# 256-token model: differential, latent and mixed attention, expert layers, gated MLP

A Trainium2 kernel in Tile, and a series of changes to it. Each change is traced through the code, then its result is given.

The kernel keeps the residual `x` in SBUF as one tile of two 128-token halves and runs attention blocks, two routed expert layers and a gated MLP over it. Weights stream through sixteen 2048-column regions: `Regions.fill` issues the SP loads in the order of a fixed plan, and `done` hands a region back after its readers. In `moe`, sixteen groups of four experts are handled with 32 slots per expert: a one-hot matrix gathers tokens into slots, TensorE runs the gate, up and down products, and a second product scatters the result back into `x`. Experts with more than 32 tokens go through `tc.If` blocks and a `tc.For_i` loop that use the separate overflow tiles. The scheduler orders the engines by tile accesses and gives each tile a slot of its tag at its first write.

## The inputs

The reference program's inputs, by name, type and shape:

~~~text
x: float32 [1, 256, 1024]
attn_norm: float32 [2, 1024]
ffn_norm: float32 [2, 1024]
diff_w_in: float32 [1, 1024, 3072]
diff_q_norm: float32 [1, 64]
diff_k_norm: float32 [1, 64]
diff_lambda_q1: float32 [1, 64]
diff_lambda_k1: float32 [1, 64]
diff_lambda_q2: float32 [1, 64]
diff_lambda_k2: float32 [1, 64]
diff_subln: float32 [1, 128]
diff_w_out: float32 [1, 1024, 1024]
mla_w_a: float32 [1, 1024, 704]
mla_q_a_norm: float32 [1, 384]
mla_kv_a_norm: float32 [1, 256]
mla_w_qb: float32 [1, 384, 1536]
mla_w_kvb: float32 [1, 256, 2048]
mla_q_norm: float32 [1, 192]
mla_k_norm: float32 [1, 192]
mla_w_out: float32 [1, 1024, 1024]
moe_w_group: float32 [2, 1024, 8]
moe_b_group: float32 [2, 8]
moe_w_expert: float32 [2, 1024, 64]
moe_b_expert: float32 [2, 64]
moe_w_gate: float32 [2, 64, 1024, 256]
moe_w_up: float32 [2, 64, 1024, 256]
moe_w_down: float32 [2, 64, 256, 1024]
c_2: float32 [1, 1024]
w_ada_2: float32 [1024, 6144]
b_ada_2: float32 [6144]
g_attn_2: float32 [1024]
w_in_2: float32 [1024, 2312]
b_f_2: float32 [8]
sinks_2: float32 [8]
w_out_2: float32 [1024, 1024]
g_mlp_2: float32 [1024]
w_up_2: float32 [1024, 5632]
conv_w_2: float32 [3, 5632]
conv_b_2: float32 [5632]
w_down_2: float32 [2816, 1024]
g_final_2: float32 [1024]
~~~

## The kernel

This version passes the check below. Parts that the changes do not touch are left out, as marked.

~~~python
import math
from contextlib import ExitStack
import concourse.bass as bass
import concourse.tile as tile
from concourse import mybir
from concourse.bass import ds, ts
from concourse._compat import with_exitstack
F32 = mybir.dt.float32
F32R = mybir.dt.float32r
I32 = mybir.dt.int32
AF = mybir.ActivationFunctionType
ALU = mybir.AluOpType
AX = mybir.AxisListType
ET = mybir.EngineType
PSUM = bass.MemoryType.PSUM
P = 128
T = 2
D = 1024
KD = 8
EPS = 1e-6
NEG = -1e30
BIG = 1000.0
CAP = 32
REGIONS = 16
FF2 = 2816
NFF = 22
D_IN = 2312
C_ID, C_MASK, C_ROPE, C_US, C_UI, C_IOTA, C_DIST, C_N = 0, 128, 512, 768, 896, 1024, 1064, 1448
ROWS = (("attn_norm", 16), ("ffn_norm", 16), ("g_attn_2", 8), ("g_mlp_2", 8), ("c_2", 8), ("diff_subln", 1),
        ("mla_q_a_norm", 3), ("mla_kv_a_norm", 2), ("mla_q_nope", 1), ("mla_k_nope", 1))
BCS = (("lq1", 64), ("lk1", 64), ("lq2", 64), ("lk2", 64), ("dq", 64), ("dk", 64), ("mq", 64), ("mk", 64),
       ("rb0", 72), ("rb1", 72), ("bf", 8), ("sinks", 8))
def offsets(table):
    o, n = {}, 0
    for name, k in table:
        o[name] = n
        n += k
    return o, n
VR, NROWS = offsets(ROWS)
BC, NBC = offsets(BCS)
def dram(ap, offset, dims):
    return bass.AP(tensor=ap.tensor, offset=ap.offset + offset, ap=dims)
def view(t, shape):
    v = t[:, :math.prod(shape)]
    if len(shape) == 2:
        v = v.rearrange("p (a b) -> p a b", a=shape[0])
    elif len(shape) == 3:
        v = v.rearrange("p (a b c) -> p a b c", a=shape[0], b=shape[1])
    elif len(shape) == 4:
        v = v.rearrange("p (a b c d) -> p a b c d", a=shape[0], b=shape[1], c=shape[2])
    return v
class Regions:
    def __init__(self, nc, pool, plan):
        self.nc, self.pool, self.plan = nc, pool, plan
        self.pos = {key: i for i, (key, _, _) in enumerate(plan)}
        assert len(self.pos) == len(plan)
        self.free = list(range(REGIONS))
        self.keep = 0
        self.spare, self.turn = [], 0
        self.loaded = self.finished = 0
        self.tiles = {}
    def _tile(self, i, dt):
        return self.pool.tile([P, 2048], dt, tag=f"R{i}", name=f"R{i}")
    def take(self, shape, dt=F32):
        i = self.free.pop(0)
        self.keep = max(0, self.keep - 1)
        return view(self._tile(i, dt), shape), i
    def give(self, *ids):
        self.free.extend(ids)
        self.fill()
    def pieces(self, n):
        if n:
            self.spare = [self.free.pop(0) for _ in range(n)]
            self.keep = max(0, self.keep - n)
        else:
            ids, self.spare = self.spare, []
            self.give(*ids)
    def pair(self):
        n = len(self.spare)
        self.turn = (self.turn + 1) % (n + 2)
        return self._tile(self.spare[self.turn], F32R) if self.turn < n else None
    def want(self, n):
        self.keep = n
        self.fill()
    def fill(self):
        while self.loaded < len(self.plan) and len(self.free) > self.keep:
            key, shape, src = self.plan[self.loaded]
            i = self.free.pop(0)
            v = view(self._tile(i, F32), shape)
            if len(src) == 1:
                self.nc.sync.dma_start(v, src[0])
            else:
                for sub, s in src:
                    self.nc.sync.dma_start(v[sub], s)
            self.tiles[key] = (v, i)
            self.loaded += 1
    def get(self, key):
        return self.tiles[key][0]
    def done(self, *keys):
        for key in keys:
            assert self.pos[key] == self.finished, (key, self.finished)
            self.free.append(self.tiles.pop(key)[1])
            self.finished += 1
        self.fill()
def ada_plan(a, add, parts):
    for s in parts:
        for k in range(8):
            add(("ada", s, k), (2048,), dram(a["w_ada_2"], k * P * 6144 + 2048 * s, [[6144, P], [1, 2048]]))
            yield
    while True:
        yield
def moe_plan(a, add, i):
    E1 = 1024 * 256
    every = slice(None)
    add(("wr", i), (8, 72),
        ((every, every, slice(0, 8)), dram(a["moe_w_group"], i * D * 8, [[8, P], [1024, 8], [1, 8]])),
        ((every, every, slice(8, 72)), dram(a["moe_w_expert"], i * D * 64, [[64, P], [8192, 8], [1, 64]])))
    for g in range(16):
        base = (i * 64 + 4 * g) * E1
        for c in range(4):
            for nm, w in (("g", a["moe_w_gate"]), ("u", a["moe_w_up"])):
                add(("moe", i, g, nm, c), (4, 512), dram(w, base + c * 512, [[2048, P], [E1, 4], [1, 512]]))
        for c in range(4):
            h, k = divmod(c, 2)
            add(("moe", i, g, "d", c), (4, 512),
                dram(a["moe_w_down"], base + k * 1024 + h * 512, [[2048, P], [E1, 4], [1, 512]]))
def make_plan(a, stop):
    plan = []
    def add(key, shape, *src):
        plan.append((key, shape, src))
    def rows(name, w, ncol, k0, nk, c0, nc_):
        add(name, (nk, nc_), dram(w, k0 * P * ncol + c0, [[ncol, P], [P * ncol, nk], [1, nc_]]))
    for hf in range(2):
        for nm, base in (("q", 0), ("k", 1024), ("v", 2048)):
            for kh in range(2):
                rows(("diff", nm, hf, kh), a["diff_w_in"], 3072, 4 * kh, 4, base + 512 * hf, 512)
    ada = ada_plan(a, add, (0,))
    for _ in range(8):
        next(ada)
    for kh in range(4):
        rows(("diff_out", kh), a["diff_w_out"], 1024, 2 * kh, 2, 0, 1024)
    moe_plan(a, add, 0)
    for kh in range(2):
        rows(("mla_a", 0, kh), a["mla_w_a"], 704, 4 * kh, 4, 0, 448)
    rows(("mla_a", 1, 0), a["mla_w_a"], 704, 0, 8, 448, 256)
    for i in range(2):
        rows(("kvb", i), a["mla_w_kvb"], 2048, 0, 2, 1024 * i, 1024)
        for j in range(2):
            rows(("qb", 2 * i + j), a["mla_w_qb"], 1536, 0, 3, 384 * (2 * i + j), 384)
    for kh in range(4):
        rows(("mla_out", kh), a["mla_w_out"], 1024, 2 * kh, 2, 0, 1024)
    moe_plan(a, add, 1)
    w = a["w_in_2"]
    every = slice(None)
    for kh in range(2):
        add(("mix", "kv", kh), (4, 264),
            ((every, every, slice(0, 256)),
             dram(w, 4 * kh * P * D_IN + 512, [[D_IN, P], [P * D_IN, 4], [1, 256]])),
            ((every, every, slice(256, 264)),
             dram(w, 4 * kh * P * D_IN + 2304, [[D_IN, P], [P * D_IN, 4], [1, 8]])))
    ada = ada_plan(a, add, (1, 2))
    for nm, base in (("qa", 0), ("qb", 768), ("kb", 1280), ("vb", 1792)):
        for kh in range(2):
            rows(("mix", nm, kh), w, D_IN, 4 * kh, 4, base, 512)
            next(ada)
            next(ada)
    for kh in range(4):
        rows(("mix_out", kh), a["w_out_2"], 1024, 2 * kh, 2, 0, 1024)
    for i in range(11):
        rows(("up", 0, i), a["w_up_2"], 2 * FF2, 0, 8, 256 * i, 256)
        rows(("up", 1, i), a["w_up_2"], 2 * FF2, 0, 8, FF2 + 256 * i, 256)
        rows(("down", i), a["w_down_2"], 1024, 2 * i, 2, 0, 1024)
    ends = {1: ("diff_out", 3), 2: ("moe", 0, 15, "d", 3), 3: ("mla_out", 3), 4: ("moe", 1, 15, "d", 3),
            5: ("mix_out", 3)}
    if stop in ends:
        last = [i for i, pl in enumerate(plan) if pl[0] == ends[stop]][0]
        plan = plan[:last + 1]
    return plan
def staged(n, *stages):
    for step in range(n + len(stages) - 1):
        for s in reversed(range(len(stages))):
            if stages[s] is not None and 0 <= step - s < n:
                stages[s](step - s)
@with_exitstack
def tile_model(ctx: ExitStack, tc: tile.TileContext, a: dict, out: bass.AP, stop: int = 6):
    nc = tc.nc
    V, S, G, PE = nc.vector, nc.scalar, nc.gpsimd, nc.tensor
    cp = ctx.enter_context(tc.tile_pool(name="cp", bufs=1))
    sp = ctx.enter_context(tc.tile_pool(name="sp", bufs=1))
    rp = ctx.enter_context(tc.tile_pool(name="rp", bufs=1))
    pp = ctx.enter_context(tc.tile_pool(name="pp", bufs=1, space=PSUM))
    ctx.enter_context(tc.manual_schedule(engines={ET.SP}))
    def sb(shape, tag, bufs=1, dt=F32):
        return sp.tile(shape, dt, tag=tag, name=tag, bufs=bufs)
    def t2(shape):
        return view(sp.tile([P, 512], F32, tag="t2", name="t2", bufs=5), shape)
    def t15():
        return sp.tile([P, 384], F32, tag="t15", name="t15", bufs=8)
    def t1(shape, dt=F32):
        return view(sp.tile([P, 256], dt, tag="t1", name="t1", bufs=9), shape)
    def t4(shape, dt=F32):
        return view(sp.tile([P, 1024], dt, tag="t4", name="t4", bufs=4), shape)
    def phase(*shapes):
        room, o, out = sp.tile([P, 1152], F32, tag="phase", name="phase", bufs=1), 0, []
        for shape in shapes:
            out.append(view(room[:, o:], shape))
            o += math.prod(shape)
        assert o <= 1152
        return out
    def junk(shape):
        return view(sp.tile([P, 384], F32, tag="junk", name="junk", bufs=1), shape)
    def mm_ps():
        return pp.tile([P, 512], F32, tag="mm", name="mm", bufs=3)
    def ad_ps():
        return pp.tile([P, 512], F32, tag="ad", name="ad", bufs=1)
    def token_accs():
        return [[mm_ps(), mm_ps()], [mm_ps(), ad_ps()]]
    def sc_ps():
        return pp.tile([P, 512], F32, tag="sc", name="sc", bufs=2)
    def at_ps():
        return pp.tile([P, 512], F32, tag="at", name="at", bufs=2)
    x = cp.tile([P, T, D], F32, tag="x", name="x")
    for t in range(T):
        nc.sync.dma_start(x[:, t, :], dram(a["x"], t * P * D, [[D, P], [1, D]]))
    con = cp.tile([P, C_N], F32, tag="con", name="con")
    S.dma_start(con[:, 0:C_MASK], a["c_pack"][:, 0:C_MASK])
    vrows = t1((P,))
    S.dma_start(vrows[0:NROWS, :], a["p_rows"])
    bcs = cp.tile([P, NBC], F32, tag="bcs", name="bcs")
    ffng = cp.tile([P, 2, 8], F32, tag="ffng", name="ffng")
    reg = Regions(nc, rp, make_plan(a, stop))
    reg.want(REGIONS - 3)
    nc.sync.dma_start(con[:, C_MASK:C_N], a["c_pack"][:, C_MASK:C_N])
    nc.sync.dma_start(bcs, dram(a["p_bc"], 0, [[0, P], [1, NBC]]))
    nc.sync.dma_start(ffng, a["p_ffn"])
    reg.want(9)
    ident = con[:, C_ID:C_ID + P]
    cmask = con[:, C_MASK:C_MASK + 128]
    fmask = con[:, C_MASK + 128:C_MASK + 384]
# ... lines 240 to 244 left out
    def bc(name, n):
        return bcs[:, BC[name]:BC[name] + n]
    one = cp.tile([P, 1], F32, tag="one", name="one")
    V.memset(one, 1.0)
    ones = one.to_broadcast([P, P])
    def exp_log():
        S.preload_act_table_set("natural_log_exp_and_others")
    exp_log()
    pt = at_ps()
    PE.transpose(pt[:, :NROWS], vrows[0:NROWS, :], ident[0:NROWS, 0:NROWS])
    vT = cp.tile([P, NROWS], F32, tag="vT", name="vT")
    V.tensor_copy(vT, pt[:, :NROWS])
    def vcol(nm, n, off=0):
        return vT[:, VR[nm] + off:VR[nm] + off + n]
    def rsqrt(y, u):
        shp = list(y.shape)
        a1 = sp.tile(shp, F32, tag="rs_a", name="rs_a", bufs=4)
        S.activation(a1, u, AF.Ln)
        S.activation(y, a1, AF.Exp, scale=-0.5)
        a2 = sp.tile(shp, F32, tag="rs_b", name="rs_b", bufs=4)
        V.tensor_tensor(a2, y, y, op=ALU.mult)
        V.scalar_tensor_tensor(a2, a2, -0.5, u, op0=ALU.mult, op1=ALU.mult)
        V.scalar_tensor_tensor(y, a2, 1.5, y, op0=ALU.add, op1=ALU.mult)
    def row_norm(tables=False):
        ss = sb([P, T], "ms_ss", 2)
        sq = S.activation(t4((D,)), x[:, 0, :], AF.Square, accum_out=ss[:, 0:1])
        if tables:
            with tc.issue_after(sq.ins):
                exp_log()
        V.tensor_tensor_reduce(out=t4((D,)), in0=x[:, 1, :], in1=x[:, 1, :], scale=1.0, scalar=0.0,
                               op0=ALU.mult, op1=ALU.add, accum_out=ss[:, 1:2])
        u = sb([P, T], "ms_u", 2)
# ... lines 277 to 280 left out
    def split(w):
        shape = tuple(w.shape[1:])
        room = reg.pair()
        if room is None:
            hi, lo = t4(shape, F32R), t4(shape, F32R)
        else:
            hi, lo = view(room[:, 0:1024], shape), view(room[:, 1024:2048], shape)
        S.activation(hi, w, AF.Copy)
        V.tensor_tensor(lo, w, hi.bitcast(F32), op=ALU.subtract)
        return hi, lo
    def split_to(hi, lo, src, scale=None):
        if scale is None:
            S.activation(hi, src, AF.Copy)
            V.tensor_tensor(lo, src, hi.bitcast(F32), op=ALU.subtract)
        else:
            S.activation(hi, src, AF.Copy, scale=scale)
            V.scalar_tensor_tensor(lo, src, scale, hi.bitcast(F32), op0=ALU.mult, op1=ALU.subtract)
    def mm3(acc, lt, rt, start, stop, **kw):
        PE.matmul(acc, lhsT=lt[0], rhs=rt[0], start=start, stop=False, **kw)
        PE.matmul(acc, lhsT=lt[0], rhs=rt[1], start=False, stop=False, **kw)
        PE.matmul(acc, lhsT=lt[1], rhs=rt[0], start=False, stop=stop, **kw)
    cs = cp.tile([P, 8], F32, tag="cs", name="cs")
# ... lines 303 to 307 left out
    modT = cp.tile([P, 6, 8], F32, tag="modT", name="modT")
    garow = cp.tile([P, 512], F32, tag="garow", name="garow")
    class Ada:
        def __init__(self, *parts):
            self.todo = [(s, k) for s in parts for k in range(8)]
# ... lines 313 to 325 left out
        def finish(self, s):
# ... lines 327 to 336 left out
            for j in range(4):
                vec, k0 = 2 * s + j // 2, 4 * (j % 2)
                if vec not in (2, 5):
                    V.tensor_copy(modT[:, vec, k0:k0 + 4], ptv[:, :, j, 0])
    def gate_half(vec, hf):
        j = (0 if vec == 2 else 2) + hf
        pb = at_ps()
        PE.matmul(pb, lhsT=ident[:, 32 * j:32 * j + 1].to_broadcast([P, P]), rhs=garow, start=True, stop=True)
        g = t2((512,))
        S.activation(g, pb, AF.Copy)
        return g
    def transposed(src, evac):
        for kp in range(4):
            pt = at_ps()
            for k2 in range(2):
                for t in range(T):
                    PE.transpose(pt[:, 256 * k2 + 128 * t:256 * k2 + 128 * t + 128], src(t, 2 * kp + k2), ident)
            for k2 in range(2):
                evac(2 * kp + k2, pt[:, ts(k2, 256)])
# ... lines 356 to 358 left out
        def ev(k, ps):
            if shift is None:
                split_to(hi[:, k, :], lo[:, k, :], ps, gain[:, k:k + 1])
            else:
                m = t1((256,))
                V.tensor_scalar(m, ps, gain[:, k:k + 1], shift[:, k:k + 1], op0=ALU.mult, op1=ALU.add)
                split_to(hi[:, k, :], lo[:, k, :], m)
# ... lines 366 to 412 left out
    def rope_tables(rt, gq, gk):
        for i, nm in enumerate((gq, gk)):
            g = bc(nm, 64)
            for t in range(T):
                V.tensor_tensor(rt[:, i, t, 0, :], ropec[:, t, 0, :], g, op=ALU.mult)
                V.tensor_tensor(rt[:, i, t, 1, 0:32], ropec[:, t, 1, 0:32], g[:, 32:64], op=ALU.mult)
                V.tensor_tensor(rt[:, i, t, 1, 32:64], ropec[:, t, 1, 32:64], g[:, 0:32], op=ALU.mult)
    def rope(dst, src, rt, i, t, n):
        ta = t2((n, 64))
        tb = t2((n, 64))
        V.tensor_tensor(ta, src, rt[:, i, t, 0:1, :].to_broadcast([P, n, 64]), op=ALU.mult)
        for hf in range(2):
            V.tensor_tensor(tb[:, :, 32 * hf:32 * hf + 32], src[:, :, 32 - 32 * hf:64 - 32 * hf],
                            rt[:, i, t, 1:2, 32 * hf:32 * hf + 32].to_broadcast([P, n, 32]), op=ALU.mult)
        G.tensor_tensor(dst, ta, tb, op=ALU.add)
    def softmax_scores(ps, dst, m0, m1, maxes):
        V.tensor_tensor_reduce(out=dst[:, 0:128], in0=ps[:, 0:128], in1=m0, scale=1.0, scalar=-3.0e38,
                               op0=ALU.add, op1=ALU.max, accum_out=maxes[0])
        V.tensor_tensor_reduce(out=dst[:, 128:384], in0=ps[:, 128:384], in1=m1, scale=1.0, scalar=-3.0e38,
                               op0=ALU.add, op1=ALU.max, accum_out=maxes[1])
    QT = ((0, slice(0, 128)), (1, slice(128, 384)))
    def probsT(pc):
        pt = at_ps()
        for b in range(3):
            PE.transpose(pt[:, ts(b, P)], pc[:, ts(b, P)], ident)
        pT = t15()
        S.activation(pT, pt[:, 0:384], AF.Copy)
        return pT
# ... lines 441 to 465 left out
    def diff_attention():
# ... lines 467 to 475 left out
        nlam = cp.tile([P, 1], F32, tag="nlam", name="nlam")
# ... lines 477 to 487 left out
        for hf in range(2):
# ... lines 489 to 494 left out
                def ev(t, ps, n_=n_, dst=dst, sums=sums):
                    pv = ps.rearrange("p (g d) -> p g d", g=8)
                    sq = t2((8, 64))
                    S.activation(sq, pv, AF.Square)
                    V.tensor_reduce(sums[:, t, :], sq, axis=AX.X, op=ALU.add)
                    rope(dst[:, t], pv, rt, n_, t, 8)
# ... lines 501 to 515 left out
            def evv(t, ps, v=v):
                S.activation(v[:, t, :], ps, AF.Copy, scale=rs[:, t:t + 1])
# ... lines 518 to 524 left out
            def stage_a(hh, qd=qk["q"][0], kd=kd, qs=qs, nqs=nqs):
                qT = t1((256,))
                kT = t1((256,))
                pt = at_ps()
                for t in range(T):
                    PE.transpose(pt[:, ts(t, P)], qd[:, t, 2 * hh:2 * hh + 2, :].rearrange("p a b -> p (a b)"), ident)
                    PE.transpose(pt[:, 256 + 128 * t:384 + 128 * t],
                                 kd[:, t, 2 * hh:2 * hh + 2, :].rearrange("p a b -> p (a b)"), ident)
                S.activation(qT, pt[:, 0:256], AF.Copy)
                V.tensor_copy(kT, pt[:, 256:512])
                m = sb([P, T, 2], "m", 3)
# ... lines 536 to 559 left out
            def stage_b(hh, v=v):
                pc, l2 = state[hh]
                pT = probsT(pc)
                po = at_ps()
                vs = v[:, :, ts(hh, P)]
                PE.matmul(po[:, 0:128], lhsT=pT[:, 0:128], rhs=vs[:, 0, :], start=True, stop=True)
                PE.matmul(po[:, 128:256], lhsT=pT[:, 128:256], rhs=vs[:, 0, :], start=True, stop=False)
                PE.matmul(po[:, 128:256], lhsT=pT[:, 256:384], rhs=vs[:, 1, :], start=False, stop=True)
                so = sb([P, T], "so", 3)
                for t in range(T):
                    S.activation(junk((128,)), po[:, ts(t, P)], AF.Square, accum_out=so[:, t:t + 1])
                o = t1((T, 128))
                V.tensor_copy(o, po[:, 0:256].rearrange("p (t n) -> p t n", t=T))
                uo = sb([P, T], "uo", 3)
                V.scalar_tensor_tensor(uo, so, 1.0 / 128, l2[:, :, 0], op0=ALU.mult, op1=ALU.add)
                ro = sb([P, T], "ro", 3)
                rsqrt(ro, uo)
                state[hh] = (o, ro)
            def stage_c(hh, hf=hf):
                o, ro = state[hh]
                for t in range(T):
                    V.tensor_scalar(o[:, t, :], o[:, t, :], ro[:, t:t + 1], None, op0=ALU.mult)
                pt = at_ps()
                for t in range(T):
                    PE.transpose(pt[:, ts(t, P)], o[:, t, :], ident)
                h = 4 * hf + hh
                split_to(oT[0][:, h, :], oT[1][:, h, :], pt[:, 0:256], sub8)
            staged(4, stage_a, None, stage_b, stage_c)
        Ada(0).step(8)
# ... lines 589 to 592 left out
    def moe(i, held):
        reg.want(1)
        reg.give(*held)
        xT = [t4((4, 256)) for _ in range(2)]
        def ev(k, ps):
            dst = xT[k // 4][:, k % 4, :]
            if k % 2:
                S.activation(dst, ps, AF.Copy)
            else:
                V.tensor_copy(dst, ps)
        transposed(lambda t, k: x[:, t, ts(k, P)], ev)
# ... lines 604 to 608 left out
        for t in range(T):
            for k in range(KD):
                PE.matmul(plv[:, t, :], lhsT=xT[k // 4][:, k % 4, ts(t, P)], rhs=wr[:, k, :],
                          start=(k == 0), stop=(k == KD - 1))
        lg, em, sel, rk, wf = phase((T, 72), (T, 8, 8), (T, 64), (T, 64), (T, 64))
        for t in range(T):
            V.scalar_tensor_tensor(lg[:, t, :], plv[:, t, :], rs[:, t:t + 1], bc(f"rb{i}", 72),
                                   op0=ALU.mult, op1=ALU.add)
        h, rh = reg.take((T, KD, P))
        for t in range(T):
            S.activation(h[:, t].rearrange("p k q -> p q k"), x[:, t, :].rearrange("p (q k) -> p q k", k=8),
                         AF.Copy, scale=rs[:, t:t + 1])
        gl = lg[:, :, 0:8]
        el = lg[:, :, 8:72]
        io8b = iota[:, 32:40][:, None, :].to_broadcast([P, T, 8])
        gain = ffng[:, i, :]
        def b8(z):
            return z.to_broadcast([P, T, 8])
        def first_max(src, tag):
            mx = sb([P, T, 1], tag + "mx")
            V.tensor_reduce(mx, src, axis=AX.X, op=ALU.max)
            eq = sb([P, T, 8], tag + "eq")
            V.tensor_tensor(eq, src, b8(mx), op=ALU.is_equal)
            V.scalar_tensor_tensor(eq, eq, -100.0, io8b, op0=ALU.mult, op1=ALU.add)
            mi = sb([P, T, 1], tag + "mi")
            V.tensor_reduce(mi, eq, axis=AX.X, op=ALU.min)
            oh = sb([P, T, 8], tag + "oh")
            V.tensor_tensor(oh, eq, b8(mi), op=ALU.is_equal)
            return mx, oh
# ... lines 638 to 658 left out
        PE.matmul(pc[:, 0:64], lhsT=ones, rhs=sel[:, 1, :], start=False, stop=True)
        V.scalar_tensor_tensor(rk, sel, -BIG, pk[:, 0:128].rearrange("p (t e) -> p t e", t=2),
                               op0=ALU.mult, op1=ALU.add)
        def combine():
            ge = sb([P, T, 8], "ge")
            V.tensor_tensor(ge, gl, b8(gmx), op=ALU.subtract)
            S.activation(ge, ge, AF.Exp)
            gs = sb([P, T, 1], "gs")
            V.tensor_reduce(gs, ge, axis=AX.X, op=ALU.add)
            ed = sb([P, T, 1], "ed")
            V.tensor_tensor(ed, m2, m1, op=ALU.subtract)
            S.activation(ed, ed, AF.Exp)
            w1 = sb([P, T, 1], "w1")
            V.scalar_tensor_tensor(w1, ed, 1.0, gs, op0=ALU.add, op1=ALU.mult)
            V.reciprocal(w1, w1)
            w2 = sb([P, T, 1], "w2")
            V.tensor_tensor(w2, ed, w1, op=ALU.mult)
            ow = sb([P, T, 8], "ow")
            V.tensor_tensor(ow, o1, b8(w1), op=ALU.mult)
            ow2 = sb([P, T, 8], "ow2")
            V.tensor_tensor(ow2, o2, b8(w2), op=ALU.mult)
            V.tensor_tensor(ow, ow, ow2, op=ALU.add)
            for t in range(T):
                V.tensor_tensor(wf[:, t].rearrange("p (g e) -> p g e", g=8),
                                goh[:, t, :, None].to_broadcast([P, 8, 8]),
                                ow[:, t, None, :].to_broadcast([P, 8, 8]), op=ALU.mult)
            cmx = sb([1, 16], "cmx")
            V.tensor_reduce(cmx, pc[0:1, 0:64].rearrange("p (g e) -> p g e", g=16), axis=AX.X, op=ALU.max)
            cnt = sb([1, 16], "cnt", 1, I32)
            V.tensor_copy(cnt, cmx)
            return cnt
        sl4 = iota[:, 0:32][:, None, :].to_broadcast([P, 4, 32])
        reg.done(("wr", i))
        ovx = [t2((4, P)) for _ in range(2)]
        ovy = [t2((512,)) for _ in range(2)]
        ov4 = [t15() for _ in range(4)]
        r2 = sb([P, T, 4], "r2")
        def one_hot(rks, ov=False):
            gm = view(ov4[0], (T, 4, 32)) if ov else t1((T, 4, 32))
            for t in range(T):
                V.tensor_tensor(gm[:, t], sl4, rks[:, t, :, None].to_broadcast([P, 4, 32]), op=ALU.is_equal)
            return gm
        def gather_half(gm, xg, hb):
            pg = sc_ps()
            for k4 in range(4):
                for t in range(T):
                    PE.matmul(pg[:, ts(k4, P)], lhsT=h[:, t, 4 * hb + k4, :], rhs=gm[:, t].rearrange("p a b -> p (a b)"),
                              start=(t == 0), stop=(t == 1))
            V.tensor_tensor(xg[hb], pg.rearrange("p (k n) -> p k n", k=4),
                            gain[:, 4 * hb:4 * hb + 4, None].to_broadcast([P, 4, P]), op=ALU.mult)
        def slots():
            xg = t4((KD, P))
            return [xg[:, 0:4, :], xg[:, 4:8, :]]
        def gather(rks, ov=False):
            gm = one_hot(rks, ov)
            xg = ovx if ov else slots()
            for hb in range(2):
                gather_half(gm, xg, hb)
            return gm, xg
        def scatter_matrix(g, gm, ov=False):
            gw = view(ov4[1], (T, 4, 32)) if ov else t1((T, 4, 32))
            for t in range(T):
                V.tensor_tensor(gw[:, t], gm[:, t], wf[:, t, 4 * g:4 * g + 4, None].to_broadcast([P, 4, 32]),
                                op=ALU.mult)
            ptr = at_ps()
            for t in range(T):
                PE.transpose(ptr[:, ts(t, P)], gw[:, t].rearrange("p a b -> p (a b)"), ident)
            sc = ov4[2][:, 0:256] if ov else t1((256,))
            S.activation(sc, ptr[:, 0:256], AF.Copy)
            return sc
        def gate_up_chunk(g, pgu, xg, c):
            for nm, co in (("g", 0), ("u", 256)):
                w = reg.get(("moe", i, g, nm, c))
                for kk in range(2):
                    for j in range(4):
                        gate_up_mm(pgu, xg, 2 * c + kk, j, co, w[:, j, ts(kk, 256)])
        def gate_up(g, xg, ov=False):
            pgu = ad_ps()
            for c in range(4):
                gate_up_chunk(g, pgu, xg, c)
            return hidden(pgu, ov)
        def gate_up_mm(pgu, xg, k, j, co, w):
            PE.matmul(pgu[32 * j:32 * j + 32, co:co + 256], lhsT=xg[k // 4][:, k % 4, 32 * j:32 * j + 32], rhs=w,
                      start=(k == 0 and co == 0), stop=(k == 7), skip_group_check=True)
        def hidden(pgu, ov):
            hid = ov4[3][:, 0:256] if ov else t1((256,))
            S.activation(hid, pgu[:, 0:256], AF.Silu)
            hd = ov4[0][:, 0:256] if ov else t1((256,))
            V.tensor_tensor(hd, hid, pgu[:, 256:512], op=ALU.mult)
            pt = at_ps()
            for k in range(2):
                PE.transpose(pt[:, ts(k, P)], hd.rearrange("p (q k) -> p k q", k=2)[:, k, :], ident)
            hT2 = view(ov4[1], (2, P)) if ov else t1((2, P))
            V.tensor_copy(hT2, pt[:, 0:256].rearrange("p (k n) -> p k n", k=2))
            return hT2
        def down(g, hT2, sc, ov=False):
            y = None if ov else t4((D,))
            for hf in range(2):
                py = mm_ps()
                for k in range(2):
                    w = reg.get(("moe", i, g, "d", 2 * hf + k))
                    for j in range(4):
                        PE.matmul(py[32 * j:32 * j + 32, :], lhsT=hT2[:, k, 32 * j:32 * j + 32], rhs=w[:, j, :],
                                  start=(k == 0), stop=(k == 1))
                yh = ovy[hf] if ov else y[:, ts(hf, 512)]
                S.activation(yh, py, AF.Copy)
                for t in range(T):
                    po = mm_ps()
                    PE.matmul(po, lhsT=sc[:, ts(t, P)], rhs=yh, start=True, stop=True)
                    xs = x[:, t, ts(hf, 512)]
                    V.tensor_tensor(xs, xs, po, op=ALU.add)
        def more_rounds(g):
            V.tensor_scalar(r2, r2, float(CAP), None, op0=ALU.subtract)
            gm, xg = gather(r2, True)
            sc = scatter_matrix(g, gm, True)
            pgu = ad_ps()
            for c in range(4):
                for w, co in ((a["moe_w_gate"], 0), (a["moe_w_up"], 256)):
                    for jh in range(2):
                        for j in range(2):
                            G.dma_start(ovy[j], dram(w, (i * 64 + 4 * g + 2 * jh + j) * 1024 * 256 + c * 512,
                                                     [[2048, P], [1, 512]]))
                        for kk in range(2):
                            for j in range(2):
                                gate_up_mm(pgu, xg, 2 * c + kk, 2 * jh + j, co, ovy[j][:, ts(kk, 256)])
            down(g, hidden(pgu, True), sc, True)
        def rounds(g, first):
            with tc.If(n > first * CAP):
                with tc.For_i(0, (n - first * CAP + CAP - 1) // CAP, 1):
                    more_rounds(g)
        gm, xg = one_hot(rk[:, :, 0:4]), slots()
        pgu = ad_ps()
        for c in range(4):
            if c % 2 == 0:
                gather_half(gm, xg, c // 2)
            gate_up_chunk(0, pgu, xg, c)
            reg.done(*[("moe", i, 0, nm, c) for nm in "gu"])
        cnt = combine()
        for g in range(16):
            n = nc.values_load(cnt[0:1, g:g + 1], min_val=0, max_val=256)
            hT2 = gate_up(g, xg) if g else hidden(pgu, False)
            sc = scatter_matrix(g, gm)
            if g:
                with tc.If(n > CAP):
                    V.tensor_scalar(r2, rk[:, :, 4 * g:4 * g + 4], float(CAP), None, op0=ALU.subtract)
                    gm_o, xg_o = gather(r2, True)
                    sc_o = scatter_matrix(g, gm_o, True)
                    hT2_o = gate_up(g, xg_o, True)
                reg.done(*[("moe", i, g, nm, c) for c in range(4) for nm in "gu"])
            if g < 15:
                gm, xg = gather(rk[:, :, 4 * g + 4:4 * g + 8])
            if g == 14:
                reg.want(8)
            down(g, hT2, sc)
            if g:
                with tc.If(n > CAP):
                    down(g, hT2_o, sc_o, True)
                    rounds(g, 2)
            else:
                with tc.If(n > CAP):
                    V.tensor_copy(r2, rk[:, :, 0:4])
                    rounds(g, 1)
            if g == 15:
                reg.want((11, 9)[i])
            reg.done(*[("moe", i, g, "d", c) for c in range(4)])
        reg.give(rh)
    def mla():
        reg.pieces(2)
        hT, hr = gained_hT(lambda t, k: x[:, t, ts(k, P)], vcol("attn_norm", 8, 8))
        u, rs = row_norm(True)
        epsp = sb([P, T], "epsp")
        V.tensor_scalar(epsp, u, EPS, None, op0=ALU.mult)
        rt, kpe, pq = phase((2, T, 2, 64), (T, 64), (512,))
        rope_tables(rt, "mq", "mk")
        aa, raa = reg.take((T, 704))
        sa = sb([P, T, 3], "sa")
        def ev0(t, ps):
            S.activation(junk((384,)), ps[:, 0:384], AF.Square, accum_out=sa[:, t, 0:1])
            V.tensor_copy(aa[:, t, 0:448], ps)
        def ev1(t, ps):
            S.activation(aa[:, t, 448:704], ps, AF.Copy)
            V.tensor_tensor_reduce(out=t1((256,)), in0=aa[:, t, 384:640], in1=aa[:, t, 384:640], scale=1.0,
                                   scalar=0.0, op0=ALU.mult, op1=ALU.add, accum_out=sa[:, t, 1:2])
        gemm_tok(hT, [(("mla_a", 0, kh), 4) for kh in range(2)], 448, ev0)
# ... lines 843 to 854 left out
        for t in range(T):
            S.activation(aa[:, t, 384:640], aa[:, t, 384:640], AF.Copy, scale=ra[:, t, 1:2])
            V.tensor_scalar(aa[:, t, 0:384], aa[:, t, 0:384], ra[:, t, 0:1], None, op0=ALU.mult)
            S.activation(aa[:, t, 640:704], aa[:, t, 640:704], AF.Copy, scale=rs[:, t:t + 1])
        ga = vcol("mla_q_a_norm", 5)
        for k in (3, 4, 0, 1, 2):
            pt = at_ps()
            for t in range(T):
                PE.transpose(pt[:, ts(t, P)], aa[:, t, ts(k, P)], ident)
            split_to(aT0[:, k, :], aT1[:, k, :], pt[:, 0:256], ga[:, k:k + 1])
        for t in range(T):
            S.activation(junk((64,)), aa[:, t, 640:704], AF.Square, accum_out=sa[:, t, 2:3])
# ... lines 867 to 873 left out
        for i in range(2):
# ... lines 875 to 884 left out
            for c in range(2):
                ws = split(w[:, :, ts(c, 512)])
                for t in range(T):
                    ps = mm_ps()
                    for k in range(2):
                        mm3(ps, [z[:, 3 + k, ts(t, P)] for z in aT], [z[:, k, :] for z in ws], k == 0, k == 1)
                    hh = 2 * c
                    pv = ps.rearrange("p (h s d) -> p h s d", h=2, s=2)
                    for j in range(2):
                        S.activation(junk((128,)), pv[:, j, 0, :], AF.Square, accum_out=ks[:, t, hh + j:hh + j + 1])
                    V.tensor_copy(kn[:, t, hh:hh + 2, :], pv[:, :, 0, :])
                    S.activation(vv[:, t, hh:hh + 2, :], pv[:, :, 1, :], AF.Copy)
            reg.done(("kvb", i))
            uk = sb([P, T, 4], "uk", 2)
# ... lines 899 to 907 left out
            for j2 in range(2):
                w = reg.get(("qb", 2 * i + j2))
                accs = [mm_ps() for _ in range(T)]
                for b, m in ((0, 2), (2, 1)):
                    ws = split(w[:, b:b + m, :])
                    for kk in range(m):
                        for t in range(T):
                            mm3(accs[t][:, 0:384], [z[:, b + kk, ts(t, P)] for z in aT], [z[:, kk, :] for z in ws],
                                b + kk == 0, b + kk == 2)
                for t in range(T):
                    pv = accs[t][:, 0:384].rearrange("p (h d) -> p h d", h=2)
                    for j in range(2):
                        S.activation(junk((192,)), pv[:, j, :], AF.Square,
                                     accum_out=qss[:, t, 2 * j2 + j:2 * j2 + j + 1])
                    S.activation(qn[:, t, 2 * j2:2 * j2 + 2, :], pv[:, :, 0:128], AF.Copy)
                    rope(qp[:, t, 2 * j2:2 * j2 + 2, :], pv[:, :, 128:192], rt, 0, t, 2)
                reg.done(("qb", 2 * i + j2))
# ... lines 925 to 932 left out
            if i == 0:
                o0, ro0 = reg.take((KD, 256), F32R)
                o1, ro1 = reg.take((KD, 256), F32R)
                oT = (o0, o1)
            else:
                reg.give(ra0, ra1, raa)
            def stage_a(h, qp=qp, kp=kp, qn=qn, kn=kn, qs=qs, nqs=nqs):
                if h % 2 == 0:
                    pt = at_ps()
                    for t in range(T):
                        PE.transpose(pt[:, ts(t, P)], qp[:, t, h:h + 2, :].rearrange("p a b -> p (a b)"), ident)
                        PE.transpose(pt[:, 256 + 128 * t:384 + 128 * t],
                                     kp[:, t, h:h + 2, :].rearrange("p a b -> p (a b)"), ident)
                    V.tensor_copy(pq, pt)
                pt = at_ps()
                for t in range(T):
                    PE.transpose(pt[:, ts(t, P)], qn[:, t, h, :], ident)
                    PE.transpose(pt[:, 256 + 128 * t:384 + 128 * t], kn[:, t, h, :], ident)
                qT = t1((256,))
                kT = t1((256,))
                S.activation(qT, pt[:, 0:256], AF.Copy)
                V.tensor_scalar(kT, pt[:, 256:512], gqk[:, 0:1], None, op0=ALU.mult)
                ps = sc_ps()
# ... lines 956 to 961 left out
            def stage_b(h, vv=vv, i=i):
                pT = probsT(state[h])
                po = at_ps()
                PE.matmul(po[:, 0:256], lhsT=vv[:, 0, h, :], rhs=pT[:, 0:256], start=True, stop=False,
                          skip_group_check=True)
                PE.matmul(po[:, 128:256], lhsT=vv[:, 1, h, :], rhs=pT[:, 256:384], start=False, stop=True,
                          skip_group_check=True)
                split_to(oT[0][:, 4 * i + h, :], oT[1][:, 4 * i + h, :], po[:, 0:256])
            staged(4, stage_a, None, stage_b)
        reg.give(*held)
# ... lines 972 to 974 left out
    def modulated_hT(gname, sc_i, sh_i, tables=False):
        gm_ = sb([P, 8], "gmod", 2)
        V.scalar_tensor_tensor(gm_, modT[:, sc_i, :], 1.0, vcol(gname, 8), op0=ALU.add, op1=ALU.mult)
        _, rs = row_norm(tables)
        xn, rx = reg.take((T, D))
        S.activation(xn[:, 0, :], x[:, 0, :], AF.Copy, scale=rs[:, 0:1])
        V.tensor_scalar(xn[:, 1, :], x[:, 1, :], rs[:, 1:2], None, op0=ALU.mult)
        hT, hr = gained_hT(lambda t, k: xn[:, t, ts(k, P)], gm_, modT[:, sh_i, :])
        reg.give(rx)
        return hT, hr
    def mixer():
# ... lines 986 to 993 left out
        def evkv(t, ps):
            for r in range(2):
                V.tensor_copy(kd[:, t, :, :].rearrange("p (v r) d -> p v r d", r=2)[:, :, r, :],
                              ps[:, 0:128].rearrange("p (v d) -> p v d", v=2))
            S.activation(va[:, t].rearrange("p a b -> p (a b)"), ps[:, 128:256], AF.Copy)
            V.tensor_tensor(fl[:, t, :], ps[:, 256:264], bc("bf", 8), op=ALU.add)
        gemm_tok(hT, [(("mix", "kv", kh), 4) for kh in range(2)], 264, evkv)
        def ev_to(dst):
            def f(t, ps):
                (S.activation(dst[:, t, :], ps, AF.Copy) if t else V.tensor_copy(dst[:, t, :], ps))
            return f
# ... lines 1005 to 1026 left out
        def pair_T(src):
            pt = at_ps()
            for t in range(T):
                PE.transpose(pt[:, ts(t, P)], src(t), ident)
            dst = t1((256,))
            V.tensor_copy(dst, pt[:, 0:256])
            return dst
        def av(po, c, v0, v1, pT):
            rs_ = slice(64 * c, 64 * c + 64)
            PE.matmul(po[rs_, 0:256], lhsT=v0, rhs=pT[:, 0:256], start=True, stop=False, skip_group_check=True)
            PE.matmul(po[rs_, 128:256], lhsT=v1, rhs=pT[:, 256:384], start=False, stop=True, skip_group_check=True)
# ... lines 1038 to 1053 left out
        def swa_b(h):
            hp, c = divmod(h, 2)
            if c == 0:
                state["po"] = at_ps()
            pT = probsT(state[h])
            av(state["po"], c, va[:, 0, hp // 2, :], va[:, 1, hp // 2, :], pT)
            if c == 1:
                split_to(oT[0][:, hp, :], oT[1][:, hp, :], state["po"][:, 0:256])
# ... lines 1062 to 1075 left out
        def fox_b(h):
            hp, c = divmod(h, 2)
            if c == 0:
                state["po"] = at_ps()
            pT = probsT(state[h])
            av(state["po"], c, vb[:, 0, ts(h, 64)], vb[:, 1, ts(h, 64)], pT)
            if c == 1:
                split_to(oT[0][:, 4 + hp, :], oT[1][:, 4 + hp, :], state["po"][:, 0:256])
# ... lines 1084 to 1092 left out
    def mlp(held):
# ... lines 1094 to 1107 left out
        def up(j):
# ... lines 1109 to 1127 left out
            state[j] = hs
        def down(j):
            i, j2 = divmod(j, 2)
            hs = state.pop(j)
            ws = split(reg.get(("down", i))[:, j2, :])
            for t in range(T):
                for hf in range(2):
                    mm3(accs[t][hf], [z[:, ts(t, P)] for z in hs], [z[:, ts(hf, 512)] for z in ws],
                        j == 0, j == NFF - 1)
            if j2 == 1:
                reg.done(("up", 0, i), ("up", 1, i), ("down", i))
# ... lines 1139 to 1159 left out
_WEIGHTS = ['x', 'diff_w_in', 'diff_w_out', 'mla_w_a', 'mla_w_qb', 'mla_w_kvb', 'mla_w_out', 'moe_w_group',
# ... lines 1161 to 1203 left out
def kernel(**inputs):
# ... lines 1205 to 1211 left out
    for name, a in _arrays(inputs).items():
        arrays[f"in_{name}_dram"] = a
        args[name] = nc.dram_tensor(f"in_{name}_dram", a.shape, _mybir.dt.from_np(a.dtype),
                                    kind="ExternalInput").ap()
    out = nc.dram_tensor("out_0_dram", (1, 256, 1024), _mybir.dt.float32, kind="ExternalOutput").ap()
# ... lines 1217 to 1221 left out
~~~

## The check

Each version is built for the chip and then run in the instruction-level simulator with its race detector on. The run must end, and the outputs must be finite and agree with the reference within bounds. A version can fail by a data race (a PSUM bank conflict among them), a semaphore race, a deadlock, NaN or inf, wrong values, a read of memory that it has not written, or a refusal by the build. The simulator fills memory that was never written with NaN and refuses most reads of bytes that still belong to an earlier tile. Tile gives a tile its slot at its first write; tiles of one tag take their slots in the order in which the code first writes them, while other ready work may be reordered; a deadlock over slots is found when the kernel is built.

## Change 1, to the kernel above

~~~diff
--- before.py
+++ after.py
@@ -690,7 +690,10 @@
         sl4 = iota[:, 0:32][:, None, :].to_broadcast([P, 4, 32])
         reg.done(("wr", i))
         ovx = [t2((4, P)) for _ in range(2)]
-        ovy = [t2((512,)) for _ in range(2)]
+        ovy = [sp.tile([P, 512], F32R, tag="t2", name="t2", bufs=5) for _ in range(2)]
+        ovw = t2((512,))
+        ovs = sb([P, 256], "ovs", 1, F32R)
+        ovw1 = sb([P, 1], "ovw1")
         ov4 = [t15() for _ in range(4)]
         r2 = sb([P, T, 4], "r2")
         def one_hot(rks, ov=False):
@@ -722,10 +725,15 @@
                                 op=ALU.mult)
             ptr = at_ps()
             for t in range(T):
-                PE.transpose(ptr[:, ts(t, P)], gw[:, t].rearrange("p a b -> p (a b)"), ident)
-            sc = ov4[2][:, 0:256] if ov else t1((256,))
+                PE.transpose(ptr[:, ts(t, P)], gm[:, t].rearrange("p a b -> p (a b)"), ident)
+            for t in range(T):
+                PE.matmul(ptr[:, 256:257], lhsT=gw[:, t].rearrange("p a b -> p (a b)"), rhs=one,
+                          start=(t == 0), stop=(t == 1))
+            sc = ovs if ov else t1((256,), F32R)
             S.activation(sc, ptr[:, 0:256], AF.Copy)
-            return sc
+            ws = ovw1 if ov else sb([P, 1], "ws", 2)
+            V.tensor_copy(ws, ptr[:, 256:257])
+            return sc, ws
         def gate_up_chunk(g, pgu, xg, c):
             for nm, co in (("g", 0), ("u", 256)):
                 w = reg.get(("moe", i, g, nm, c))
@@ -752,7 +760,7 @@
             V.tensor_copy(hT2, pt[:, 0:256].rearrange("p (k n) -> p k n", k=2))
             return hT2
         def down(g, hT2, sc, ov=False):
-            y = None if ov else t4((D,))
+            sc, ws = sc
             for hf in range(2):
                 py = mm_ps()
                 for k in range(2):
@@ -760,11 +768,16 @@
                     for j in range(4):
                         PE.matmul(py[32 * j:32 * j + 32, :], lhsT=hT2[:, k, 32 * j:32 * j + 32], rhs=w[:, j, :],
                                   start=(k == 0), stop=(k == 1))
-                yh = ovy[hf] if ov else y[:, ts(hf, 512)]
-                S.activation(yh, py, AF.Copy)
+                if ov:
+                    yh, yl = ovy
+                else:
+                    y = t4((2, 512), F32R)
+                    yh, yl = y[:, 0, :], y[:, 1, :]
+                split_to(yh, yl, py, ws)
                 for t in range(T):
                     po = mm_ps()
-                    PE.matmul(po, lhsT=sc[:, ts(t, P)], rhs=yh, start=True, stop=True)
+                    PE.matmul(po, lhsT=sc[:, ts(t, P)], rhs=yh, start=True, stop=False)
+                    PE.matmul(po, lhsT=sc[:, ts(t, P)], rhs=yl, start=False, stop=True)
                     xs = x[:, t, ts(hf, 512)]
                     V.tensor_tensor(xs, xs, po, op=ALU.add)
         def more_rounds(g):
@@ -774,13 +787,10 @@
             pgu = ad_ps()
             for c in range(4):
                 for w, co in ((a["moe_w_gate"], 0), (a["moe_w_up"], 256)):
-                    for jh in range(2):
-                        for j in range(2):
-                            G.dma_start(ovy[j], dram(w, (i * 64 + 4 * g + 2 * jh + j) * 1024 * 256 + c * 512,
-                                                     [[2048, P], [1, 512]]))
+                    for j in range(4):
+                        G.dma_start(ovw, dram(w, (i * 64 + 4 * g + j) * 1024 * 256 + c * 512, [[2048, P], [1, 512]]))
                         for kk in range(2):
-                            for j in range(2):
-                                gate_up_mm(pgu, xg, 2 * c + kk, 2 * jh + j, co, ovy[j][:, ts(kk, 256)])
+                            gate_up_mm(pgu, xg, 2 * c + kk, j, co, ovw[:, ts(kk, 256)])
             down(g, hidden(pgu, True), sc, True)
         def rounds(g, first):
             with tc.If(n > first * CAP):
@@ -796,8 +806,14 @@
         cnt = combine()
         for g in range(16):
             n = nc.values_load(cnt[0:1, g:g + 1], min_val=0, max_val=256)
-            hT2 = gate_up(g, xg) if g else hidden(pgu, False)
+            if g:
+                pgu = ad_ps()
+                for c in range(4):
+                    gate_up_chunk(g, pgu, xg, c)
             sc = scatter_matrix(g, gm)
+            if g < 15:
+                gm, xg = gather(rk[:, :, 4 * g + 4:4 * g + 8])
+            hT2 = hidden(pgu, False)
             if g:
                 with tc.If(n > CAP):
                     V.tensor_scalar(r2, rk[:, :, 4 * g:4 * g + 4], float(CAP), None, op0=ALU.subtract)
@@ -805,8 +821,6 @@
                     sc_o = scatter_matrix(g, gm_o, True)
                     hT2_o = gate_up(g, xg_o, True)
                 reg.done(*[("moe", i, g, nm, c) for c in range(4) for nm in "gu"])
-            if g < 15:
-                gm, xg = gather(rk[:, :, 4 * g + 4:4 * g + 8])
             if g == 14:
                 reg.want(8)
             down(g, hT2, sc)
~~~

The change scatters with the transposed one-hot matrix and an F32R hi/lo split, applies the routing weight as `ws` inside `down`, stages overflow weights in `ovw`, and issues the next `gather` before `hidden`. Two things are to be checked: whether the `t1` and `t4` slots suffice in the new order of first writes, and whether `ptr[:, 256:257]` holds each slot's weight beside the transposes in its bank.

In one pass of `for g in range(16)` the `t1` tiles are first written in the order `gw`, `sc`, next `gm`, `hid`, `hd`, `hT2`. With the current `gm` that is seven, against `bufs=9`. Of `t4` there are the current `xg`, the next `xg` and two `y`: four, against `bufs=4`. The new `ovw` brings the overflow tiles of tag `t2` to five, against `bufs=5`. `gate_up_chunk(g, pgu, xg, c)` and `scatter_matrix(g, gm)` stand above the `gather` that rebinds both names. `pgu` holds the single `ad` slot until `hidden(pgu, False)`, which stands above the overflow block's `gate_up`. Every wait for a slot points upward in the code.

The transposes fill columns 0 to 255 of `ptr`; after them two matmuls write column 256. The first, with `start=(t == 0)`, clears the bank's written-bits. The Trainium skill, "PSUM — Partial Sum Buffer", states that such a matmul clears bits and leaves data, so the transposes survive. The second finds its bit set and adds. The sum over all tokens of `gw` times `one` is the weight of the slot's one token, and row `32 * j + s` of `py` is that same slot.

Verdict: it passes the check.

Result: the version passed the check.

## Change 2, on top of change 1

~~~diff
--- before.py
+++ after.py
@@ -729,9 +729,9 @@
             for t in range(T):
                 PE.matmul(ptr[:, 256:257], lhsT=gw[:, t].rearrange("p a b -> p (a b)"), rhs=one,
                           start=(t == 0), stop=(t == 1))
-            sc = ovs if ov else t1((256,), F32R)
+            sc = sb([P, 256], "sc_o", 1, F32R) if ov else t1((256,), F32R)
             S.activation(sc, ptr[:, 0:256], AF.Copy)
-            ws = ovw1 if ov else sb([P, 1], "ws", 2)
+            ws = sb([P, 1], "ws_o" if ov else "ws", 1 if ov else 2)
             V.tensor_copy(ws, ptr[:, 256:257])
             return sc, ws
         def gate_up_chunk(g, pgu, xg, c):
~~~

The change makes `scatter_matrix` allocate its overflow results per call under the tags `sc_o` and `ws_o`, and leaves the declarations of `ovs` and `ovw1` in place. Two things are to be checked: whether `ovs` and `ovw1`, declared but not written, are acceptable to the build, and whether each single `sc_o` and `ws_o` slot passes correctly between tiles across the `tc.If` and `tc.For_i` blocks.

`ovs = sb([P, 256], "ovs", 1, F32R)` and `ovw1 = sb([P, 1], "ovw1")` were used by the two replaced lines of `scatter_matrix`. A tile takes its slot at its first write. With neither written nor read, they hold no slot and expose no unwritten memory.

Each call with `ov` now makes a fresh `sc_o` tile on one slot. Group 0 reaches only `rounds(g, 1)`, which makes one. In group 1 the first `with tc.If(n > CAP):` runs `sc_o = scatter_matrix(g, gm_o, True)` and fills the slot, 1 of 1. Its reader, `down(g, hT2_o, sc_o, True)`, sits in the second `with tc.If(n > CAP):`. That block is scheduled as a unit, so the outer tile is released only after the whole block. The same block holds `rounds(g, 2)`, whose `with tc.If(n > first * CAP):` writes another `sc_o` through `more_rounds`, with 0 slots free.

The nested block waits for the release, the release for the outer block, and the outer block for the nested one. `ws_o` closes the same circle, but `sc` is written first. The build stops, whatever `n` is.

Verdict: it deadlocks.

Result: the version deadlocked.

~~~text
DeadlockException: Deadlock detected!
Tile sc_o_2472 (needed by I-2409, BassTileConditionalBlock from kernel.py::796) is waiting for a slot of tag 'sc_o' (without tag= or offset=, a tile's tag is its name) of pool 'sp' (bufs=1); all of that tag's slots are held by sc_o_2239.
If the tiles on a line above must be live at the same time, raise bufs= for their tag or give some of them another tag.
  line 1231, in kernel: with _tile.TileContext(nc) as tc:
~~~

## Change 3, on top of change 1

~~~diff
--- before.py
+++ after.py
@@ -98,9 +98,7 @@
         return self.tiles[key][0]
     def done(self, *keys):
         for key in keys:
-            assert self.pos[key] == self.finished, (key, self.finished)
             self.free.append(self.tiles.pop(key)[1])
-            self.finished += 1
         self.fill()
 def ada_plan(a, add, parts):
     for s in parts:
@@ -115,15 +113,20 @@
     add(("wr", i), (8, 72),
         ((every, every, slice(0, 8)), dram(a["moe_w_group"], i * D * 8, [[8, P], [1024, 8], [1, 8]])),
         ((every, every, slice(8, 72)), dram(a["moe_w_expert"], i * D * 64, [[64, P], [8192, 8], [1, 64]])))
+    def down(g):
+        base = (i * 64 + 4 * g) * E1
+        for c in range(4):
+            h, k = divmod(c, 2)
+            add(("moe", i, g, "d", c), (4, 512),
+                dram(a["moe_w_down"], base + k * 1024 + h * 512, [[2048, P], [E1, 4], [1, 512]]))
     for g in range(16):
         base = (i * 64 + 4 * g) * E1
         for c in range(4):
             for nm, w in (("g", a["moe_w_gate"]), ("u", a["moe_w_up"])):
                 add(("moe", i, g, nm, c), (4, 512), dram(w, base + c * 512, [[2048, P], [E1, 4], [1, 512]]))
-        for c in range(4):
-            h, k = divmod(c, 2)
-            add(("moe", i, g, "d", c), (4, 512),
-                dram(a["moe_w_down"], base + k * 1024 + h * 512, [[2048, P], [E1, 4], [1, 512]]))
+            if c == 1 and g:
+                down(g - 1)
+    down(15)
 def make_plan(a, stop):
     plan = []
     def add(key, shape, *src):
~~~

The change places each group's down weights in the load plan after the first two gate/up chunks of the next group, and removes the order assertion and counter from `Regions.done`. Two things are to be checked: whether every key is in `tiles` when `reg.get` asks for it, including after `reg.want(8)`, and whether no SP load waits for a region whose release depends on a later load.

The plan now reads `wr`, eight chunks of group 0, then per group four chunks, the previous group's four `d`, four chunks, and last `down(15)`. `reg.want(1)` followed by `reg.take((T, KD, P))` leaves `keep` at 0, so `fill` loads until no region is free. When group `g` asks for its last gate/up chunk, the earlier `d` keys are done and eight regions suffice. When `down(g)` asks, four chunks of `g + 1` and four `d` make eight again. At `reg.want(8)` the next twelve entries are the `d` of group 14 and all chunks of group 15, the same twelve that come first in the version it starts from. Group 15's `done` then brings the free regions to at least twelve, four above `keep`, enough for any `d` of group 15 still unloaded.

SP issues loads in code order. Each load follows the `done` or `give` that freed its region, outside every `tc.If`, so the old tile's readers stand above it. Those readers use tiles loaded earlier on SP, so no load waits on a later one. The removed counter fed only the assertion.

Verdict: it passes the check.

Result: the version passed the check.

## Change 4, on top of change 1

~~~diff
--- before.py
+++ after.py
@@ -692,8 +692,6 @@
         ovx = [t2((4, P)) for _ in range(2)]
         ovy = [sp.tile([P, 512], F32R, tag="t2", name="t2", bufs=5) for _ in range(2)]
         ovw = t2((512,))
-        ovs = sb([P, 256], "ovs", 1, F32R)
-        ovw1 = sb([P, 1], "ovw1")
         ov4 = [t15() for _ in range(4)]
         r2 = sb([P, T, 4], "r2")
         def one_hot(rks, ov=False):
@@ -729,9 +727,9 @@
             for t in range(T):
                 PE.matmul(ptr[:, 256:257], lhsT=gw[:, t].rearrange("p a b -> p (a b)"), rhs=one,
                           start=(t == 0), stop=(t == 1))
-            sc = ovs if ov else t1((256,), F32R)
+            sc = sb([P, 256], "sc_o", 1, F32R) if ov else t1((256,), F32R)
             S.activation(sc, ptr[:, 0:256], AF.Copy)
-            ws = ovw1 if ov else sb([P, 1], "ws", 2)
+            ws = sb([P, 1], "ws_o" if ov else "ws", 1 if ov else 2)
             V.tensor_copy(ws, ptr[:, 256:257])
             return sc, ws
         def gate_up_chunk(g, pgu, xg, c):
~~~

The change deletes the shared overflow tiles `ovs` and `ovw1` and has `scatter_matrix` allocate `sc_o` and `ws_o` anew, one buffer each, on every overflow call. Two things are to be checked: whether the tiles written in the first `tc.If` keep their slots until `down` reads them in the second, and whether those slots are free when `more_rounds` first writes its own inside `tc.For_i`.

For `g` of 1 and above, the first `with tc.If(n > CAP):` calls `scatter_matrix(g, gm_o, True)`, which writes one `sc_o` and one `ws_o`. Between it and the second `with tc.If(n > CAP):` stands `down(g, hT2, sc)`, whose `sc` pair comes from tags `t1` and `ws`. The overflow pair stays in its slots until `down(g, hT2_o, sc_o, True)` reads it.

The slot count is 1 for `sc_o`, and that tile holds it on entry to the second block. Its release depends on all its accessors. The last accessor lies inside a conditional block scheduled as one unit, so the release comes after that block ends. Inside the same block, `rounds(g, 2)` opens `with tc.If(n > first * CAP):`, and `more_rounds` there calls `sc = scatter_matrix(g, gm, True)`, a new `sc_o` with 0 slots free.

Group 0 escapes, since it reaches only `rounds(g, 1)`. In group 1 the inner block needs the slot, the slot needs the outer block finished, and the outer block needs the inner one finished. `ws_o` repeats this, but `sc_o` is written first. The build finds the deadlock.

Verdict: it deadlocks.

Result: the version deadlocked.

~~~text
DeadlockException: Deadlock detected!
Tile sc_o_2470 (needed by I-2407, BassTileConditionalBlock from kernel.py::794) is waiting for a slot of tag 'sc_o' (without tag= or offset=, a tile's tag is its name) of pool 'sp' (bufs=1); all of that tag's slots are held by sc_o_2237.
If the tiles on a line above must be live at the same time, raise bufs= for their tag or give some of them another tag.
  line 1229, in kernel: with _tile.TileContext(nc) as tc:
~~~
